# A change to a kernel

A Trainium2 kernel in Tile for eight cores. Each change is traced through the code before it is run; then its result is given, and at the end why.

## The inputs

From the reference program:

~~~python
D_MODEL = 1024
BATCH = 1
SEQ = 256
DEPTH = 1
N_MIXERS = 4
NORM_EPS = 1e-6
NEG_INF = -1e30
F32 = jnp.float32
MOBA_HEADS = 16
MOBA_HEAD_DIM = D_MODEL // MOBA_HEADS
MOBA_BLOCK = 256
MOBA_TOPK = 3
MOBA_Q_CHUNK = 16
RWKV_HEAD_DIM = 64
RWKV_HEADS = D_MODEL // RWKV_HEAD_DIM
RWKV_DECAY_LORA = 64
RWKV_AAA_LORA = 64
RWKV_GATE_LORA = 160
RWKV_GN_EPS = 64e-5
RWKV_N_MIX = 6
SSD_D_INNER = 2 * D_MODEL
SSD_HEAD_DIM = 64
SSD_HEADS = SSD_D_INNER // SSD_HEAD_DIM
SSD_GROUPS = 4
SSD_STATE = 128
SSD_CONV = 4
SSD_CHUNK = 128
SSD_CONV_DIM = SSD_D_INNER + 2 * SSD_GROUPS * SSD_STATE
SSD_IN_DIM = SSD_D_INNER + SSD_CONV_DIM + SSD_HEADS
SSD_NORM_EPS = 1e-5
CONF_KERNEL = 31
CONF_LN_EPS = 1e-5
D_FF = 2816
FFN_CONV = 3
kernel_name = 'hybrid_moba_rwkv7_ssd_conformer'
~~~

The reference program's inputs, by name, type and shape, before any split over the cores:

~~~text
x: bfloat16 [1, 256, 1024]
norm_mix: bfloat16 [1, 1024]
norm_ffn: bfloat16 [1, 1024]
norm_final: bfloat16 [1024]
ffn_w_up: bfloat16 [1, 1024, 5632]
ffn_conv_w: bfloat16 [1, 3, 5632]
ffn_conv_b: bfloat16 [1, 5632]
ffn_w_down: bfloat16 [1, 2816, 1024]
moba_w_qkv: bfloat16 [1, 1024, 3072]
moba_w_o: bfloat16 [1, 1024, 1024]
rwkv_mu: bfloat16 [0, 6, 1024]
rwkv_w_rkv: bfloat16 [0, 3, 1024, 1024]
rwkv_w0: bfloat16 [0, 1024]
rwkv_w1: bfloat16 [0, 1024, 64]
rwkv_w2: bfloat16 [0, 64, 1024]
rwkv_a0: bfloat16 [0, 1024]
rwkv_a1: bfloat16 [0, 1024, 64]
rwkv_a2: bfloat16 [0, 64, 1024]
rwkv_g1: bfloat16 [0, 1024, 160]
rwkv_g2: bfloat16 [0, 160, 1024]
rwkv_k_k: bfloat16 [0, 1024]
rwkv_k_a: bfloat16 [0, 1024]
rwkv_r_k: bfloat16 [0, 16, 64]
rwkv_gn_w: bfloat16 [0, 1024]
rwkv_gn_b: bfloat16 [0, 1024]
rwkv_w_o: bfloat16 [0, 1024, 1024]
ssd_w_in: bfloat16 [0, 1024, 5152]
ssd_conv_w: bfloat16 [0, 4, 3072]
ssd_conv_b: bfloat16 [0, 3072]
ssd_dt_bias: bfloat16 [0, 32]
ssd_a_log: bfloat16 [0, 32]
ssd_d: bfloat16 [0, 32]
ssd_norm_w: bfloat16 [0, 2048]
ssd_w_out: bfloat16 [0, 2048, 1024]
conf_w_pw1: bfloat16 [0, 1024, 2048]
conf_b_pw1: bfloat16 [0, 2048]
conf_dw_w: bfloat16 [0, 31, 1024]
conf_dw_b: bfloat16 [0, 1024]
conf_ln_w: bfloat16 [0, 1024]
conf_ln_b: bfloat16 [0, 1024]
conf_w_pw2: bfloat16 [0, 1024, 1024]
conf_b_pw2: bfloat16 [0, 1024]
~~~

## The kernel

This version passes the check below.

~~~python
import concourse.bass as bass
from concourse import mybir
from concourse.masks import make_identity
RG = [list(range(8))]
BF = mybir.dt.bfloat16
F16 = mybir.dt.float16
F32 = mybir.dt.float32
ALU = mybir.AluOpType
AF = mybir.ActivationFunctionType
AX = mybir.AxisListType
ET = mybir.EngineType
FT = [(0, 128), (128, 128), (256, 96)]
FS = 352
DFF = 2816
EPS = 1e-6
SEPS = 1024 * EPS
def input_shard_spec():
    c8 = ("core_a", "core_b", "hbm")
    return {
        "moba_w_o": (None, None, c8),
        "ffn_w_down": (None, None, c8),
    }
def kernel(tc, ins, outs):
    nc = tc.nc
    out = outs[0][0]
    x = ins["x"][0]
    wqkv = ins["moba_w_qkv"][0]
    wo = ins["moba_w_o"][0]
    wup = ins["ffn_w_up"][0]
    wdn = ins["ffn_w_down"][0]
    cw = ins["ffn_conv_w"][0].rearrange("j (g f) -> (j g) f", g=2)
    cb = ins["ffn_conv_b"][0].rearrange("(g f) -> g f", g=2)
    with tc.sbuf_pool(name="sb", bufs=1) as sb, tc.psum_pool(name="ps", bufs=1) as ps:
        oall = [sb.tile([128, 8, 128], BF, name=f"oall{b}") for b in range(2)]
        xall = [sb.tile([128, 8, 128], BF, name=f"xall{b}") for b in range(2)]
        sall = [sb.tile([128, 8, 1], F32, name=f"sall{b}") for b in range(2)]
        hall = [[sb.tile([128, 8, 128], BF, name=f"hall{b}{t}") for t in range(3)] for b in range(2)]
        tall = [sb.tile([128, 8, 1], F32, name=f"tall{b}") for b in range(2)]
        yall = [sb.tile([128, 8, 128], BF, name=f"yall{b}") for b in range(2)]
        shared = [t[:] for t in (*oall, *xall, *sall, *tall, *yall)]
        shared += [hall[b][t][0:fn] for b in range(2) for t, (f0, fn) in enumerate(FT)]
        with tc.manual_schedule(engines={ET.PE, ET.Activation, ET.DVE, ET.Pool, ET.SP}), \
                tc.collective(replica_groups=RG, shared_outs=shared, sems=24) as cc:
            sems = list(cc.sems)
            def gather(dst, src):
                r = sems.pop()
                inc = cc.remote_dma_broadcast_einops(dst, src, remote_sem=r, repeat="R p f -> S p R f")
                cc.wait_inc(r, inc, acquire=[dst])
            x_sb = [sb.tile([128, 1024], BF, name=f"x_sb{b}") for b in range(2)]
            nc.sync.dma_start(out=x_sb[0][:], in_=x[0:128, :])
            nc.scalar.dma_start(out=x_sb[1][:], in_=x[128:256, :])
            rows = sb.tile([8, 128], BF, name="rows")
            nc.scalar.dma_start(out=rows[:], in_=ins["norm_mix"][0].rearrange("(k p) -> k p", p=128))
            pid = nc.sync.partition_id()
            w_sb = [sb.tile([128, 8, 128], BF, name=f"w{i}_sb") for i in range(3)]
            def load_w(i):
                nc.sync.dma_start(
                    out=w_sb[i][:],
                    in_=wqkv[:, bass.ds(pid * 128 + i * 1024, 128)].rearrange("(k p) e -> p k e", p=128))
            load_w(1)
            for h in range(2):
                nc.sync.dma_start(
                    out=w_sb[0][:, 4 * h:4 * h + 4, :],
                    in_=wqkv[512 * h:512 * h + 512, bass.ds(pid * 128, 128)].rearrange("(k p) e -> p k e", p=128))
            crow = sb.tile([8, FS], BF, name="crow")
            nc.sync.dma_start(out=crow[0:6, :], in_=cw[:, bass.ds(pid * FS, FS)])
            nc.sync.dma_start(out=crow[6:8, :], in_=cb[:, bass.ds(pid * FS, FS)])
            load_w(2)
            wo_sb = sb.tile([128, 8, 128], BF, name="wo_sb")
            nc.sync.dma_start(out=wo_sb[:], in_=wo.rearrange("(k p) c -> p k c", p=128))
            row2 = sb.tile([1, 2, 128], BF, name="row2")
            nc.sync.dma_start(out=row2[:, 0, :], in_=ins["norm_ffn"][0:1, bass.ds(pid * 128, 128)])
            nc.sync.dma_start(out=row2[:, 1, :], in_=ins["norm_final"][bass.ds(pid * 128, 128)].unsqueeze(0))
            wup_sb = sb.tile([128, 8, 2, FS], BF, name="wup_sb")
            def load_up(h, g):
                nc.sync.dma_start(
                    out=wup_sb[:, 2 * h:2 * h + 2, g, :],
                    in_=wup[256 * h:256 * h + 256, bass.ds(pid * FS + g * DFF, FS)].rearrange("(k p) e -> p k e", p=128))
            for q in range(4):
                load_up(q, 0)
            load_up(0, 1)
            def gated_up(q):
                nc.gpsimd.memset(wup_sb[0:1, 2 * q:2 * q + 1, 1, 0:2], 0.0)
                load_up(q, 1)
            wdn_sb = [sb.tile([128, 8, 128], BF, name=f"wdn_sb{t}") for t in range(3)]
            wdr = wdn.rearrange("(r f) c -> f r c", r=8)
            def load_dn(pieces):
                for t, h in pieces:
                    f0, fn = FT[t]
                    nc.gpsimd.memset(wdn_sb[t][0:1, 4 * h:4 * h + 4, 0:2], 0.0)
                    nc.sync.dma_start(out=wdn_sb[t][0:fn, 4 * h:4 * h + 4], in_=wdr[f0:f0 + fn, 4 * h:4 * h + 4])
            dum = sb.tile([128, 128], BF, name="dum")
            nc.vector.memset(dum[:], 0.0)
            tiny = sb.tile([1, 8], F32, name="tiny")
            nc.vector.memset(tiny[:], 0.0)
            identb = sb.tile([128, 128], BF, name="identb")
            make_identity(nc, identb[:])
            half = sb.tile([128, 2], F32, name="half")
            nc.gpsimd.memset(half[:], -0.5)
            epst = sb.tile([128, 1], F32, name="epst")
            nc.gpsimd.memset(epst[:], SEPS)
            mask = sb.tile([128, 2, 128], BF, name="mask")
            nc.gpsimd.memset(mask[:], 0.0)
            nc.gpsimd.affine_select(
                out=mask[:, 1, :], in_=mask[:, 1, :], compare_op=ALU.is_ge, fill=-1e30,
                base=0, pattern=[[-1, 128]], channel_multiplier=1)
            nc.scalar.activation(out=tiny[:, 1:2], in_=tiny[:, 0:1], func=AF.Exp)
            onesb = sb.tile([128, 1], BF, name="onesb")
            nc.vector.memset(onesb[:], 1.0)
            ones16 = sb.tile([128, 128], F16, name="ones16")
            nc.vector.memset(ones16[:], 1.0)
            u_sb = sb.tile([128, 3, 2, 258], BF, name="u_sb")
            nc.vector.memset(u_sb[:, :, :, 0:2], 0.0)
            ident16 = sb.tile([128, 128], F16, name="ident16")
            nc.vector.tensor_copy(ident16[:], identb[:])
            onesr = sb.tile([1, 128], BF, name="onesr")
            nc.vector.memset(onesr[:], 1.0)
            def warm(n, tag, name):
                d = ps.tile([128, 128], F32, name=name, tag=tag)
                for _ in range(n):
                    nc.tensor.matmul(d[:], lhsT=dum[:], rhs=dum[:], start=True, stop=True)
            pid_t = nc.tensor.partition_id()
            warm(14, "p7", "wm0")
            tps = [ps.tile([128, 2, 2, 128], BF, name=f"tp{kk}", tag=f"p{kk}") for kk in range(4)]
            gp = ps.tile([128, 8], BF, name="gp", tag="p4")
            for b in range(2):
                for k in range(8):
                    nc.tensor.transpose(tps[k // 2][:, k % 2, b, :], x_sb[b][:, k * 128:(k + 1) * 128], identb[:])
                if b == 0:
                    nc.tensor.transpose(gp[:], rows[:], identb[0:8, 0:8])
            gT = sb.tile([128, 8], F32, name="gT")
            junk = sb.tile([128, 2, 512], BF, name="junk")
            ss = sb.tile([128, 2, 2], F32, name="ss")
            ms = sb.tile([128, 2], F32, name="ms")
            rs = sb.tile([128, 2], F32, name="rs")
            dg = sb.tile([128, 2, 128], F16, name="dg")
            for b in range(2):
                nc.scalar.activation(out=junk[:, 0, :], in_=x_sb[b][:, 0:512], func=AF.Square, scale=2.0 ** -9,
                                     accum_out=ss[:, b, 0:1])
                nc.vector.scalar_tensor_tensor(
                    out=junk[:, 1, :], in0=x_sb[b][:, 512:1024], scalar=2.0 ** -18, in1=x_sb[b][:, 512:1024],
                    op0=ALU.mult, op1=ALU.mult, accum_out=ss[:, b, 1:2])
            nc.vector.tensor_scalar(out=gT[:], in0=gp[:], scalar1=1.0 / 16, scalar2=None, op0=ALU.mult)
            for b in range(2):
                nc.vector.tensor_scalar(out=ms[:, b:b + 1], in0=ss[:, b, 0:1], scalar1=ss[:, b, 1:2], scalar2=SEPS * 2.0 ** -18,
                                        op0=ALU.add, op1=ALU.add)
            nc.gpsimd.tensor_tensor(out=rs[:], in0=ms[:], in1=half[:], op=ALU.pow)
            hT = sb.tile([128, 8, 256], F16, name="hT")
            def hev(k):
                src = tps[k // 2][:, k % 2].rearrange("p b s -> p (b s)")
                if k // 2 % 2 == 0:
                    nc.scalar.activation(out=hT[:, k, :], in_=src, func=AF.Copy, scale=gT[:, k:k + 1])
                else:
                    nc.vector.tensor_scalar(out=hT[:, k, :], in0=src, scalar1=gT[:, k:k + 1], scalar2=None, op0=ALU.mult)
            for k in (0, 1, 2, 3, 4, 5, 6):
                hev(k)
            for b in range(2):
                nc.vector.tensor_scalar(out=dg[:, b, :], in0=ident16[:], scalar1=rs[:, b:b + 1], scalar2=None, op0=ALU.mult)
            hev(7)
            kp = ps.tile([128, 256], F32, name="kp", tag="p5")[:]
            qp = ps.tile([128, 256], F32, name="qp", tag="p6")[:]
            rbp = ps.tile([128, 2, 128], F32, name="rbp", tag="p4")
            rb = sb.tile([128, 256], F32, name="rb")
            qT = sb.tile([128, 256], F16, name="qT")
            kT = sb.tile([128, 256], F16, name="kT")
            v_sb = sb.tile([128, 2, 128], BF, name="v_sb")
            sps = [[ps.tile([128, 128 + 128 * b], F32, name=f"sp{b}{h}", tag=f"p{2 * b + h}") for h in range(2)] for b in range(2)]
            def kmm(k):
                nc.tensor.matmul(kp, lhsT=w_sb[1][:, k, :], rhs=hT[:, k, :], start=k == 0, stop=k == 7)
            def qmm(k):
                nc.tensor.matmul(qp, lhsT=w_sb[0][:, k, :], rhs=hT[:, k, :], start=k == 0, stop=k == 7)
            def smask(b):
                for h in range(2):
                    nc.tensor.matmul(sps[b][h][:], lhsT=identb[:], rhs=mask[:, 1 - b:2, :].rearrange("p j k -> p (j k)"),
                                     start=True, stop=False)
            def score(b):
                for h in range(2):
                    hs = slice(64 * h, 64 * h + 64)
                    nc.tensor.matmul(sps[b][h][:], lhsT=qT[hs, 128 * b:128 * b + 128], rhs=kT[hs, 0:128 + 128 * b],
                                     start=False, stop=True)
            vp = [ps.tile([128, 128], F32, name=f"vp{b}", tag=["p7", "p4"][b]) for b in range(2)]
            def vmm(b):
                for k in range(8):
                    nc.tensor.matmul(vp[b][:], lhsT=hT[:, k, b * 128:(b + 1) * 128], rhs=w_sb[2][:, k, :],
                                     start=k == 0, stop=k == 7)
            for k in (0, 2, 3, 1, 6):
                kmm(k)
            qmm(0)
            qmm(2)
            kmm(4)
            qmm(3)
            qmm(1)
            kmm(5)
            nc.tensor.matmul(rbp[:].rearrange("p b s -> p (b s)"), lhsT=ones16[:],
                             rhs=dg[:].rearrange("p b s -> p (b s)"), start=True, stop=True)
            kmm(7)
            cp = ps.tile([128, 4, 8], BF, name="cp", tag="p7")
            for t, (f0, fn) in enumerate(FT):
                nc.tensor.transpose(cp[0:fn, t, :], crow[:, f0:f0 + fn], identb[0:8, 0:8])
            for k in range(4, 8):
                qmm(k)
            smask(0)
            smask(1)
            nc.scalar.copy(rb[:], rbp[:].rearrange("p b s -> p (b s)"))
            cTb = sb.tile([128, 3, 8], BF, name="cTb")
            nc.scalar.copy(cTb[:, 0:2, :], cp[:, 0:2, :])
            nc.scalar.copy(cTb[0:96, 2, :], cp[0:96, 2, :])
            cT = sb.tile([128, 3, 8], F32, name="cT")
            nc.scalar.copy(cT[:, 0:2, :], cTb[:, 0:2, :])
            nc.scalar.copy(cT[0:96, 2, :], cTb[0:96, 2, :])
            for b in range(2):
                bs = slice(128 * b, 128 * b + 128)
                nc.vector.tensor_tensor(out=kT[:, bs], in0=kp[:, bs], in1=rb[:, bs], op=ALU.mult)
                nc.vector.scalar_tensor_tensor(out=qT[:, bs], in0=qp[:, bs], scalar=0.125, in1=rb[:, bs], op0=ALU.mult, op1=ALU.mult)
                score(b)
                if b == 0:
                    vmm(0)
            diag = sb.tile([128, 3, 6, 128], BF, name="diag")
            def diags(t, eng):
                fn = FT[t][1]
                eng.tensor_tensor(out=diag[0:fn, t, :, 0:fn], in0=identb[0:fn, 0:fn].unsqueeze(1).broadcast_to([fn, 6, fn]),
                                        in1=cTb[0:fn, t, 0:6].unsqueeze(2).broadcast_to([fn, 6, fn]), op=ALU.mult)
            diags(0, nc.gpsimd)
            diags(1, nc.gpsimd)
            HS = [[slice(0, 64), slice(64, 128)], [slice(0, 128)]]
            P = [[sb.tile([128, 128 + 128 * b], F16, name=f"P{b}{h}") for h in range(2)] for b in range(2)]
            nm = sb.tile([128, 2, 2], F32, name="nm")
            l = sb.tile([128, 2, 2], F32, name="l")
            rl = sb.tile([128, 2, 2], F32, name="rl")
            PT = sb.tile([128, 3, 2, 128], BF, name="PT")
            oT = [sb.tile([128, 128], BF, name=f"oT{b}") for b in range(2)]
            def rmax(b, h):
                nc.vector.tensor_reduce(out=nm[:, b, h:h + 1], in_=sps[b][h][:], axis=AX.X, op=ALU.max, negate=True)
            def exps(b, h):
                nc.scalar.activation(out=P[b][h][:], in_=sps[b][h][:], func=AF.Exp, bias=nm[:, b, h:h + 1],
                                     accum_out=l[:, b, h:h + 1])
            def pnorm(b, h):
                nc.vector.reciprocal(out=rl[:, b, h:h + 1], in_=l[:, b, h:h + 1])
                nc.vector.tensor_scalar(out=P[b][h][:], in0=P[b][h][:], scalar1=rl[:, b, h:h + 1], scalar2=None, op0=ALU.mult)
            def ptr(b, h):
                pt = ps.tile([128, b + 1, 128], F16, name=f"pt{b}{h}", tag=f"p{2 * b + h}")
                for kb in range(b + 1):
                    nc.tensor.transpose(pt[:, kb, :], P[b][h][:, kb * 128:(kb + 1) * 128], ident16[:])
                return pt
            def pv(b):
                op = ps.tile([128, 128], F32, name=f"op{b}", tag=f"p{5 + b}")
                for h in range(2):
                    hs = slice(64 * h, 64 * h + 64)
                    for kb in range(b + 1):
                        nc.tensor.matmul(op[hs, :], lhsT=v_sb[:, kb, hs], rhs=PT[:, b + kb, h, :], start=kb == 0, stop=kb == b)
                for cs in HS[b]:
                    nc.vector.tensor_copy(oT[b][:, cs], op[:, cs])
                    gather(oall[b][:, :, cs], oT[b][:, cs])
            rmax(0, 0)
            rmax(0, 1)
            exps(0, 0)
            exps(0, 1)
            nc.scalar.activation(out=v_sb[:, 0, :], in_=vp[0][:], func=AF.Copy, scale=rs[:, 0:1])
            pnorm(0, 0)
            warm(6, "p5", "wmb")
            pt = ptr(0, 0)
            warm(3, "p6", "wmc")
            nc.scalar.copy(PT[:, 0, 0, :], pt[:, 0])
            pnorm(0, 1)
            rmax(1, 0)
            exps(1, 0)
            pt = ptr(0, 1)
            vmm(1)
            nc.vector.tensor_copy(PT[:, 0, 1, :], pt[:, 0])
            rmax(1, 1)
            pv(0)
            gated_up(1)
            gated_up(2)
            warm(3, "p7", "wma")
            cp2 = ps.tile([128, 130], F32, name="cp2", tag="p0")
            nc.tensor.matmul(cp2[:, 0:1], lhsT=row2[:, 0, :], rhs=onesr[:, 0:1], start=True, stop=True)
            nc.tensor.matmul(cp2[:, 2:130], lhsT=onesr[:], rhs=row2[:, 1, :], start=True, stop=True, skip_group_check=True)
            g2 = sb.tile([128, 1], F32, name="g2")
            gf = sb.tile([128, 128], F32, name="gf")
            nc.vector.tensor_copy(g2[:], cp2[:, 0:1])
            pnorm(1, 0)
            pt10 = ptr(1, 0)
            exps(1, 1)
            nc.scalar.activation(out=tiny[:, 2:3], in_=tiny[:, 0:1], func=AF.Silu)
            nc.scalar.activation(out=v_sb[:, 1, :], in_=vp[1][:], func=AF.Copy, scale=rs[:, 1:2])
            nc.vector.tensor_copy(PT[:, 1:3, 0, :], pt10[:])
            pnorm(1, 1)
            pt11 = ptr(1, 1)
            nc.vector.tensor_copy(PT[:, 1:3, 1, :], pt11[:])
            x1T = [sb.tile([128, 128], BF, name=f"x1T{b}") for b in range(2)]
            x1g = [sb.tile([128, 128], BF, name=f"x1g{b}") for b in range(2)]
            sq = sb.tile([128, 2, 128], BF, name="sq")
            s1 = [sb.tile([128, 1], F32, name=f"s1{b}") for b in range(2)]
            def project_mm(b, cs):
                n = cs.stop - cs.start
                x1p = ps.tile([128, n], F32, name=f"x1p{b}{cs.start}", tag=["p5", "p6", "p7"][2 if cs.start else b])
                nc.tensor.matmul(x1p[:], lhsT=x_sb[b][:, bass.ds(pid_t * 128, 128)], rhs=identb[:, cs], start=True, stop=False)
                for k in range(8):
                    nc.tensor.matmul(x1p[:], lhsT=wo_sb[:, k, :], rhs=oall[b][:, k, cs], start=False, stop=k == 7)
                return x1p
            def project_ev(b, cs, x1p):
                nc.vector.tensor_scalar(out=x1g[b][:, cs], in0=x1p[:], scalar1=g2[:], scalar2=None, op0=ALU.mult)
                gather(xall[b][:, :, cs], x1g[b][:, cs])
                nc.scalar.activation(out=sq[:, b, cs], in_=x1p[:], func=AF.Square)
            def project_sv(b, cs, x1p):
                nc.scalar.copy(x1T[b][:, cs], x1p[:])
            def partial(b):
                s1p = ps.tile([128, 1], F32, name=f"s1p{b}", tag=f"p{2 + b}")
                nc.tensor.matmul(s1p[:], lhsT=sq[:, b, :], rhs=onesb[:], start=True, stop=True)
                nc.scalar.activation(out=s1[b][:], in_=s1p[:], func=AF.Copy, bias=SEPS / 8)
                gather(sall[b][:], s1[b][:])
            nc.scalar.activation(out=gf[:], in_=cp2[:, 2:130], func=AF.Copy, scale=32.0)
            warm(4, "p1", "wm1")
            xp = []
            for cs in HS[0]:
                xp.append(project_mm(0, cs))
                project_ev(0, cs, xp[-1])
            for cs, x1p in zip(HS[0], xp):
                project_sv(0, cs, x1p)
            warm(8, "p1", "wm2")
            partial(0)
            pv(1)
            gated_up(3)
            diags(2, nc.vector)
            load_dn([(0, 0), (0, 1)])
            warm(6, "p1", "wm3")
            hid = sb.tile([128, 3, 256], BF, name="hid")
            sg = sb.tile([128, 3, 256], F32, name="sg")
            rb2 = [sb.tile([128, 128], F32, name=f"rb2{b}") for b in range(2)]
            dg2 = sb.tile([128, 2, 128], F16, name="dg2")
            st = sb.tile([128, 2, 2], F32, name="st")
            ups = {}
            def up_g(b, t, g):
                f0, fn = FT[t]
                if g == 0:
                    ups[b, t] = ps.tile([128, 2, 128], F32, name=f"up{b}{t}", tag=f"p{t}")
                for k in range(8):
                    nc.tensor.matmul(ups[b, t][0:fn, g, :], lhsT=wup_sb[:, k, g, f0:f0 + fn], rhs=xall[b][:, k, :],
                                     start=k == 0, stop=k == 7)
            def up(b, t):
                up_g(b, t, 0)
                up_g(b, t, 1)
            def stat(b):
                nc.vector.tensor_reduce(out=st[:, b, 0:1], in_=sall[b][:, :, 0], axis=AX.X, op=ALU.add)
                nc.gpsimd.tensor_tensor(out=st[:, b, 1:2], in0=st[:, b, 0:1], in1=half[:, 0:1], op=ALU.pow)
            def sdiag(b):
                nc.vector.tensor_scalar(out=dg2[:, b, :], in0=ident16[:], scalar1=st[:, b, 1:2], scalar2=32.0,
                                        op0=ALU.mult, op1=ALU.mult)
            def bcast(b):
                rp = ps.tile([128, 128], F32, name=f"rp{b}", tag="p4")
                nc.tensor.matmul(rp[:], lhsT=ones16[:], rhs=dg2[:, b, :], start=True, stop=True)
                nc.scalar.copy(rb2[b][:], rp[:])
            def evac(b, t):
                fn = FT[t][1]
                nc.vector.tensor_tensor(out=u_sb[0:fn, t, :, 2 + 128 * b:130 + 128 * b], in0=ups[b, t][0:fn],
                                        in1=rb2[b][0:fn, :].unsqueeze(1).broadcast_to([fn, 2, 128]), op=ALU.mult)
            cvs = {}
            def conv(b, t):
                fn = FT[t][1]
                c = ps.tile([128, 2, 128], F32, name=f"cv{b}{t}", tag=[["p7", "p3"], ["p3", "p7"], ["p7", "p0"]][t][b])
                for g in range(2):
                    for j in range(3):
                        nc.tensor.matmul(c[0:fn, g, :], lhsT=diag[0:fn, t, 2 * j + g, 0:fn],
                                         rhs=u_sb[0:fn, t, g, 128 * b + j:128 * b + j + 128], start=j == 0, stop=j == 2)
                cvs[b, t] = c
            def gate(b, t):
                fn = FT[t][1]
                c = cvs[b, t]
                bs = slice(128 * b, 128 * b + 128)
                nc.scalar.activation(out=sg[0:fn, t, bs], in_=c[0:fn, 0, :], func=AF.Silu, bias=cT[0:fn, t, 6:7])
                nc.vector.scalar_tensor_tensor(out=hid[0:fn, t, bs], in0=c[0:fn, 1, :], scalar=cT[0:fn, t, 7:8],
                                               in1=sg[0:fn, t, bs], op0=ALU.add, op1=ALU.mult)
                gather(hall[b][t][0:fn], hid[0:fn, t, bs])
            acc = [[sb.tile([128, 128], F32, name=f"acc{t}{g}") for g in range(2)] for t in range(3)]
            def tap(b, t, g):
                fn = FT[t][1]
                nc.scalar.activation(out=acc[t][g][0:fn], in_=u_sb[0:fn, t, g, 128 * b:128 * b + 128], func=AF.Identity,
                                     scale=cT[0:fn, t, g:g + 1], bias=cT[0:fn, t, 6 + g:7 + g])
            def madd(b, t, g, j):
                fn = FT[t][1]
                nc.vector.scalar_tensor_tensor(
                    out=acc[t][g][0:fn], in0=u_sb[0:fn, t, g, 128 * b + j:128 * b + j + 128],
                    scalar=cT[0:fn, t, 2 * j + g:2 * j + g + 1], in1=acc[t][g][0:fn], op0=ALU.mult, op1=ALU.add)
            def gsilu(b, t):
                fn = FT[t][1]
                nc.scalar.activation(out=sg[0:fn, t, 128 * b:128 * b + 128], in_=acc[t][0][0:fn], func=AF.Silu)
            def gmul(b, t):
                fn = FT[t][1]
                bs = slice(128 * b, 128 * b + 128)
                nc.vector.tensor_tensor(out=hid[0:fn, t, bs], in0=acc[t][1][0:fn], in1=sg[0:fn, t, bs], op=ALU.mult)
                gather(hall[b][t][0:fn], hid[0:fn, t, bs])
            yps, yss = {}, {}
            def down(b, t):
                fn = FT[t][1]
                if t == 0:
                    yps[b] = ps.tile([128, 128], F32, name=f"yp{b}", tag=f"p{5 + b}")
                    nc.tensor.matmul(yps[b][:], lhsT=x1T[b][:], rhs=identb[:], start=True, stop=False)
                for r in range(8):
                    nc.tensor.matmul(yps[b][:], lhsT=hall[b][t][0:fn, r, :], rhs=wdn_sb[t][0:fn, r, :], start=False,
                                     stop=t == 2 and r == 7)
            def yout(b):
                yj = sb.tile([128, 128], F32, name=f"yj{b}")
                ys = sb.tile([128, 4], F32, name=f"ys{b}")
                yg = sb.tile([128, 128], BF, name=f"yg{b}")
                nc.scalar.activation(out=yj[:], in_=yps[b][:], func=AF.Square, accum_out=ys[:, 0:1])
                gather(tall[b][:], ys[:, 0:1])
                nc.vector.tensor_tensor(out=yg[:], in0=yps[b][:], in1=gf[:], op=ALU.mult)
                gather(yall[b][:], yg[:])
                yss[b] = ys
            def total(b):
                ys = yss[b]
                nc.vector.tensor_reduce(out=ys[:, 1:2], in_=tall[b][:, :, 0], axis=AX.X, op=ALU.add)
                nc.scalar.activation(out=ys[:, 2:3], in_=ys[:, 1:2], func=AF.Sqrt, bias=epst[:])
            def final(b):
                ys = yss[b]
                nc.vector.reciprocal(out=ys[:, 3:4], in_=ys[:, 2:3])
                yf = sb.tile([128, 1024], BF, name=f"yf{b}")
                nc.vector.tensor_scalar(out=yf[:], in0=yall[b][:].rearrange("p r c -> p (r c)"), scalar1=ys[:, 3:4], scalar2=None,
                                        op0=ALU.mult)
                nc.sync.dma_start(out=out[b * 128:b * 128 + 128, :], in_=yf[:])
            stat(0)
            sdiag(0)
            up_g(0, 0, 0)
            up_g(0, 1, 0)
            up_g(0, 2, 0)
            bcast(0)
            xp1 = project_mm(1, HS[1][0])
            project_ev(1, HS[1][0], xp1)
            project_sv(1, HS[1][0], xp1)
            up_g(0, 0, 1)
            evac(0, 0)
            up_g(0, 1, 1)
            partial(1)
            load_dn([(1, 0), (1, 1), (2, 0), (2, 1)])
            tap(0, 0, 0)
            tap(0, 0, 1)
            evac(0, 1)
            madd(0, 0, 0, 1)
            stat(1)
            madd(0, 0, 1, 1)
            madd(0, 0, 0, 2)
            tap(0, 1, 0)
            tap(0, 1, 1)
            up_g(0, 2, 1)
            evac(0, 2)
            gsilu(0, 0)
            sdiag(1)
            madd(0, 0, 1, 2)
            gmul(0, 0)
            up(1, 0)
            conv(0, 2)
            bcast(1)
            madd(0, 1, 0, 1)
            madd(0, 1, 1, 1)
            evac(1, 0)
            madd(0, 1, 0, 2)
            gate(0, 2)
            gsilu(0, 1)
            madd(0, 1, 1, 2)
            gmul(0, 1)
            up(1, 1)
            evac(1, 1)
            up(1, 2)
            conv(1, 0)
            evac(1, 2)
            gate(1, 0)
            conv(1, 1)
            gate(1, 1)
            conv(1, 2)
            gate(1, 2)
            down(0, 0)
            down(0, 1)
            down(0, 2)
            yout(0)
            nc.scalar.activation(out=tiny[:, 3:4], in_=tiny[:, 0:1], func=AF.Sqrt)
            down(1, 0)
            down(1, 1)
            down(1, 2)
            yout(1)
            total(0)
            total(1)
            final(0)
            final(1)
~~~

## The check

Each version is built for the chip and then run in the instruction-level simulator with its race detector on. The run must end, and the outputs must be finite and agree with the reference within bounds. A version can fail by a data race, a semaphore race, a deadlock, NaN or inf, wrong values, a read of memory that it has not written, or a refusal by the build. The simulator fills memory that was never written with NaN and refuses most reads of bytes that still belong to an earlier tile. Tile gives a tile its slot at its first write; tiles of one tag take their slots in the order in which the code first writes them, while other ready work may be reordered; a deadlock over slots is found when the kernel is built.

## Change 1, to the kernel above

~~~diff
--- before.py
+++ after.py
@@ -277,15 +277,18 @@
             nc.tensor.matmul(cp2[:, 2:130], lhsT=onesr[:], rhs=row2[:, 1, :], start=True, stop=True, skip_group_check=True)
             g2 = sb.tile([128, 1], F32, name="g2")
             gf = sb.tile([128, 128], F32, name="gf")
+            for h in range(2):
+                nc.vector.reciprocal(out=rl[:, 1, h:h + 1], in_=l[:, 1, h:h + 1])
+            for h in range(2):
+                nc.vector.tensor_scalar(out=P[1][h][:], in0=P[1][h][:], scalar1=rl[:, 1, h:h + 1], scalar2=None, op0=ALU.mult)
             nc.vector.tensor_copy(g2[:], cp2[:, 0:1])
-            pnorm(1, 0)
-            pt10 = ptr(1, 0)
             exps(1, 1)
             nc.scalar.activation(out=tiny[:, 2:3], in_=tiny[:, 0:1], func=AF.Silu)
             nc.scalar.activation(out=v_sb[:, 1, :], in_=vp[1][:], func=AF.Copy, scale=rs[:, 1:2])
+            warm(5, "p1", "wm1")
+            pt10 = ptr(1, 0)
+            pt11 = ptr(1, 1)
             nc.vector.tensor_copy(PT[:, 1:3, 0, :], pt10[:])
-            pnorm(1, 1)
-            pt11 = ptr(1, 1)
             nc.vector.tensor_copy(PT[:, 1:3, 1, :], pt11[:])
             x1T = [sb.tile([128, 128], BF, name=f"x1T{b}") for b in range(2)]
             x1g = [sb.tile([128, 128], BF, name=f"x1g{b}") for b in range(2)]
@@ -310,16 +313,15 @@
                 nc.scalar.activation(out=s1[b][:], in_=s1p[:], func=AF.Copy, bias=SEPS / 8)
                 gather(sall[b][:], s1[b][:])
             nc.scalar.activation(out=gf[:], in_=cp2[:, 2:130], func=AF.Copy, scale=32.0)
-            warm(4, "p1", "wm1")
             xp = []
             for cs in HS[0]:
                 xp.append(project_mm(0, cs))
                 project_ev(0, cs, xp[-1])
             for cs, x1p in zip(HS[0], xp):
                 project_sv(0, cs, x1p)
-            warm(8, "p1", "wm2")
+            pv(1)
+            warm(5, "p1", "wm2")
             partial(0)
-            pv(1)
             gated_up(3)
             diags(2, nc.vector)
             load_dn([(0, 0), (0, 1)])
@@ -422,11 +424,11 @@
             sdiag(0)
             up_g(0, 0, 0)
             up_g(0, 1, 0)
-            up_g(0, 2, 0)
-            bcast(0)
             xp1 = project_mm(1, HS[1][0])
             project_ev(1, HS[1][0], xp1)
             project_sv(1, HS[1][0], xp1)
+            up_g(0, 2, 0)
+            bcast(0)
             up_g(0, 0, 1)
             evac(0, 0)
             up_g(0, 1, 1)
@@ -457,9 +459,9 @@
             gate(0, 2)
             gsilu(0, 1)
             madd(0, 1, 1, 2)
-            gmul(0, 1)
             up(1, 1)
             evac(1, 1)
+            gmul(0, 1)
             up(1, 2)
             conv(1, 0)
             evac(1, 2)
~~~

### Trace

1. The hunks in order.
 - Hunk 1 removes `pnorm(1, 0)`, `pnorm(1, 1)` and the two `ptr` calls from their places. It puts two `reciprocal` and two `tensor_scalar` instructions over h = 0, 1 on `l`, `rl`, `P[1][0]`, `P[1][1]` ahead of the `g2` copy and of `exps(1, 1)`. `warm(5, "p1", "wm1")` and both `ptr` calls then come after the `v_sb[:, 1, :]` activation (tags p1, p2, p3).
 - Hunk 2 drops `warm(4, "p1", "wm1")`, moves `pv(1)` (tag p6, `oall[1]`, one semaphore) ahead of `wm2`, and cuts `wm2` from 8 to 5 matmuls.
 - Hunk 3 moves `up_g(0, 2, 0)` (p2) and `bcast(0)` (p4) behind the block-1 projection (p6).
 - Hunk 4 moves `gmul(0, 1)` behind `up(1, 1)` and `evac(1, 1)`.

2. Who writes `l[:, 1, h]` before the new reciprocals? The only writer of `l` is `exps`: `accum_out=l[:, b, h:h + 1]`. Calls in code order are `exps(0, 0)`, `exps(0, 1)`, `exps(1, 0)`, then the new loops, then `exps(1, 1)`.
 - Trip h = 0 reads `l[:, 1, 0:1]`, written by `exps(1, 0)`. This is good.
 - Trip h = 1 reads `l[:, 1, 1:2]`, whose sole writer `exps(1, 1)` stands later.
 The tile `l` has its slot since `exps(0, 0)`, but the bytes of column (1, 1) were never written.

3. Could `exps(1, 1)` run first all the same? Its inputs are `sps[1][1]` and `nm[:, 1, 1:2]` from `rmax(1, 1)`, both ready early. Dependencies are drawn from the traced order, however: the reciprocal reads `l[:, 1, 1:2]` and the later activation writes it. That is write-after-read, so ScalarE waits for VectorE. The same holds for `P[1][1]`, which the new `tensor_scalar` reads and writes before `exps(1, 1)` overwrites it. No edge makes the reciprocal wait for the sum. The read therefore meets unwritten bytes on every permitted order.

4. Who writes `P[1][1]` before `in0=P[1][h][:]` at h = 1? The tile is named `P11`, has its own storage, and is written only by `exps(1, 1)` and the normaliser. The first touch is the in-place `tensor_scalar`, so its `in0` is a second read of never-written data, with `rl[:, 1, 1:2]` itself made from unwritten bytes.

5. Would the result be right if those reads went unreported? `exps(1, 1)` afterwards replaces `P[1][1]` with raw exponentials, and nothing divides them again before `ptr(1, 1)`. `PT[:, 1:3, 1, :]` would hold unnormalised weights, so head 1 of block 1 would be scaled by its row sum. The NaN in `rl` and in the first `P[1][1]` would not survive into PT. Wrong values are thus a later consequence, not the first meeting.

6. Do the moved p1, p2, p3 tiles form a slot cycle? On p1, `pt01` is read by `nc.vector.tensor_copy(PT[:, 0, 1, :], pt[:, 0])`, which precedes `wm1`; `wm1`, `wm2`, `wm3` then follow in code order. `pt10` on p2 follows `sp10`, whose last reader is `exps(1, 0)`; `pt11` on p3 follows `sp11`, whose last reader `exps(1, 1)` is written before it. Both are copied out by VectorE with nothing waiting backward. No cycle.

7. Does `pv(1)` before `partial(0)` lack an input or a bank? `op1` on p6 follows `wmc`, and `x1p10` takes p6 after it. `v_sb[:, 1, :]` and both PT copies precede the call. The block-0 projections use p5 and p7. This closes.

8. Does hunk 3 break a bank? `up02` on p2 still follows `s1p0`; `rp0` on p4 still follows `vp1`, read by the `v_sb` activation. `evac(0, 0)`, the first reader of `rb2[0]`, still follows `bcast(0)`. `project_mm(1, ...)` needs the gather of `oall[1]`, issued in `pv(1)`. Closed.

9. Does hunk 4 lose a value? `gmul(0, 1)` reads `acc[1][1]` and `sg[0:fn, 1, 0:128]`; `evac(1, 1)` writes `u_sb` columns 130 to 257 of t = 1 and touches neither. The gathers number 3 (pv) + 3 (project) + 2 + 6 + 4 = 18 of 24 semaphores, each popped once, in one order on all cores.

10. Weighing: hunks 2 to 4 close. The h = 1 reciprocal reads `l[:, 1, 1:2]` before its only writer, certain on every schedule, and `P[1][1]` follows. Unnormalised weights would come after. The forecast is that the check stops on a read of memory never written; NaN on the way is the nearest alternative name for the same event.

Verdict before the run: it reads memory that it has not written, or goes out of bounds (chance of passing: 2 in 100).

### Result

The version read memory that it had not written, or went out of bounds.

~~~text
concourse.bass_interp.WorkerFailure: Worker process crashed during simulation: 1 (exit code 1), 2 (exit code 1), 3 (exit code 1), 4 (exit code 1), 5 (exit code 1), 6 (exit code 1), 7 (exit code 1), 8 (exit code 1)
Worker 1 raised RuntimeError: Attempt to read data for sbuf tensor l_315 (id: 65) accessed memory that's uninitialized
(The other workers' errors are in this exception's `raised`, and on stderr.)
~~~

## Trying a fix

Steps 2 and 3 already found it: the `l` of the message is the sum tile, and its unwritten column (1, 1) reaches `reciprocal` at h = 1. `exps(1, 1)` must precede both loops; moving it there also feeds `P[1][1]` and keeps the batched normalisation.

~~~diff
--- before.py
+++ after.py
@@ -278,4 +278,5 @@
             g2 = sb.tile([128, 1], F32, name="g2")
             gf = sb.tile([128, 128], F32, name="gf")
+            exps(1, 1)
             for h in range(2):
                 nc.vector.reciprocal(out=rl[:, 1, h:h + 1], in_=l[:, 1, h:h + 1])
@@ -283,5 +284,4 @@
                 nc.vector.tensor_scalar(out=P[1][h][:], in0=P[1][h][:], scalar1=rl[:, 1, h:h + 1], scalar2=None, op0=ALU.mult)
             nc.vector.tensor_copy(g2[:], cp2[:, 0:1])
-            exps(1, 1)
             nc.scalar.activation(out=tiny[:, 2:3], in_=tiny[:, 0:1], func=AF.Silu)
             nc.scalar.activation(out=v_sb[:, 1, :], in_=vp[1][:], func=AF.Copy, scale=rs[:, 1:2])
~~~

The inputs of `exps(1, 1)`, `sps[1][1]` and `nm[:, 1, 1:2]`, are produced earlier, so both sums and both `P` tiles exist before the loops, and normalised weights reach `PT`. No tile, space or semaphore is added; 18 of 24 semaphores stay in use. The tag orders and the early `pv(1)` show no backward wait. What remains is a second fault in the other hunks, hidden by the early stop, which seems unlikely. Chance of passing: 93 in 100.

The patched version passed the check.

The run confirms that moving `exps(1, 1)` above both loops cures the fault, and that hunks 2 to 4 pass together with it; no hunk was tested alone, and the patched version was not run on a chip. The patch supplies the missing values and does not merely quiet the check. All of the change's batching stays. The `g2` copy now stands behind multiplies that need the result of `exps(1, 1)`.

## Why change 1 failed

Every read of a tile in this kernel needs a writer that the code places above it. A later writer gives a write-after-read dependence, which holds the writer back and supplies nothing. That dependence is read from the code's order; the message shows the unwritten read of `l`. Before the change, `pnorm(1, 1)` stood after `exps(1, 1)`.

A chip would be harmed too (not run): `ptr(1, 1)` would transpose exponentials that nothing had normalised.

The trace in hindsight. Step 2 decided it by listing the writers of `l` in call order, and step 3 ruled out an early `exps(1, 1)`. The first result settles that the check stops at the read of `l`, before the second read in step 4 or the wrong values in step 5 can show. The patched version has neither. Its pass also supports steps 6 to 9, since those moves remain in it. Recounted, the gathers are 18 of 24 semaphores. No step rested on left-out lines.

To carry over. When a per-head sequence is split into loops over all heads and hoisted, check for each trip, the last included, that the head's producer (here the `accum_out` of its exponential) is still written above the loop.
